# A change to a kernel

A Trainium2 kernel in raw Bass. Each change is traced through the code before it is run; then its result is given, and at the end why.

## The inputs

From the reference program:

~~~python
D_MODEL = 2048
BATCH = 1
SEQ = 256
DEPTH = 2
D_FOURIER = D_MODEL // 2
FOURIER_GROUPS = 8
FOURIER_GROUP_DIM = D_FOURIER // FOURIER_GROUPS
V_HEAD_DIM = 128
D_ATTN = D_MODEL // 2
N_HEADS = D_ATTN // V_HEAD_DIM
QK_NOPE_DIM = 128
QK_ROPE_DIM = 64
QK_HEAD_DIM = QK_NOPE_DIM + QK_ROPE_DIM
Q_LORA_RANK = D_MODEL // 4
KV_LORA_RANK = D_MODEL // 8
D_MIX = D_FOURIER + D_ATTN
IN_SPLITS = (D_FOURIER, D_FOURIER, Q_LORA_RANK, KV_LORA_RANK, QK_ROPE_DIM, D_ATTN)
D_IN = sum(IN_SPLITS)
ROPE_THETA = 10000.0
Q_BLOCK = 128
NORM_EPS = 1e-6
DEEPNORM_ALPHA = (2 * DEPTH) ** 0.25
DEEPNORM_BETA = (8 * DEPTH) ** -0.25
EPS = 1e-6
POOL_WINDOWS = (2, 4, 8, 16)
POOL_GROUPS = len(POOL_WINDOWS)
POOL_WIDTH = D_MODEL // 2
POOL_GC = POOL_WIDTH // POOL_GROUPS
DSA_HEADS = 16
DSA_HEAD_DIM = 64
DSA_WIDTH = DSA_HEADS * DSA_HEAD_DIM
IDX_HEADS = 16
IDX_DIM = 64
DSA_MAX_TOPK = 256
SWA_Q_HEADS = 32
SWA_KV_HEADS = 4
SWA_HEAD_DIM = 64
SWA_WIDTH = SWA_Q_HEADS * SWA_HEAD_DIM
def setup_inputs(seed=0):
    out = dict(first_inputs(seed))
    for name, value in second_inputs(seed + 1).items():
        if name != "x":
            out[name + "_2"] = value
    return out
def setup_inputs(seed=0):
    import zlib
    import numpy as np
    out = dict(_drawn_inputs(seed))
    spreads = {}
    factors = {'b_ada': 4.751,
     'q_norm': 8.0,
     'w_q_b': 3.031,
     'kv_norm': 8.0,
     'even_norm_2': 3.85,
     'even_pool_scale_2': 8.0,
     'even_q_gain_2': 8.0,
     'even_k_gain_2': 8.0,
     'odd_norm_2': 8.0,
     'odd_q_gain_2': 8.0,
     'odd_k_gain_2': 8.0,
     'odd_sinks_2': 34.63}
    for name, (base, spread) in spreads.items():
        noise = np.random.default_rng([zlib.crc32(name.encode()), seed]).standard_normal(out[name].shape)
        drawn = base * np.exp(spread * noise) if base else spread * noise
        out[name] = jnp.asarray(drawn.astype(out[name].dtype))
    for name, factor in factors.items():
        out[name] = (out[name] * factor).astype(out[name].dtype)
    return out
~~~

## The kernel

This version passes the check below. Parts that the changes do not touch are left out, as marked.

~~~python
import math
from collections import Counter
from contextlib import ExitStack
import numpy as np
import concourse.bass as bass
from concourse import mybir
F32 = mybir.dt.float32
F32R = mybir.dt.float32r
I32 = mybir.dt.int32
ALU = mybir.AluOpType
ACT = mybir.ActivationFunctionType
AX = mybir.AxisListType
D = 2048
S = 256
KT = D // 128
# ... lines 16 to 20 left out
SC = 1.0 / math.sqrt(192.0)
NSTG = 5
# ... lines 23 to 32 left out
PLACE = dict(qn=16, kvn=24, ps=28, en=36, on=52, even_q_gain_2=68, even_k_gain_2=69, odd_q_gain_2=70, odd_k_gain_2=71)
NV = 72
class Free:
    def __init__(self, bufs):
        self.free = [(b, ()) for b in bufs]
    def get(self):
        return self.free.pop(0)
    def put(self, b, *signals):
        self.free.append((b, signals))
class Plan:
    def __init__(self):
# ... lines 44 to 46 left out
        self.jobs = []
        self.banks = Free([0, 1])
# ... lines 49 to 52 left out
        self.stgs = Free(range(NSTG))
        self.accs = Free([0, 1])
# ... lines 55 to 60 left out
        self.h = [None] * KT
        self.z = [None] * KT
        self.y = [None] * KT
        self.half = {}
        self.x = {}
        self.mod = {}
# ... lines 67 to 72 left out
    def tick(self, name, by=1):
        self.count[name] += by
        return (name, self.count[name])
    def step(self, kind, **s):
        self.order.append((kind, s))
        return s
# ... lines 79 to 83 left out
    def start(self, gen):
        self.queued.append(gen)
    def round(self):
        while self.queued and len(self.active) < WINDOW:
            self.active.append(self.queued.pop(0))
# ... lines 89 to 96 left out
    def take(self, bufs):
        while not bufs.free:
            yield
        return bufs.get()
    def now(self, bufs):
        while not bufs.free:
            self.round()
        return bufs.get()
# ... lines 105 to 110 left out
    def prep(self, job):
        slot, free = self.stgs.get()
        job["slot"] = slot
        ld = self.tick(f"landed{slot}", 16 * len(job["src"]))
        job["ld"] = ld
        self.step("load", slot=slot, src=job["src"], free=free)
        if job["mode"] == "split":
            hi, hfree = self.his.get()
            lo, lfree = self.los.get()
            job["hi"], job["lo"] = hi, lo
            a, b = self.tick("hi"), self.tick("lo")
            self.step("split", slot=slot, n=job["n"], hi=hi, lo=lo, ld=ld, hfree=hfree, lfree=lfree, hi_done=a)
            self.stgs.put(slot, b)
            job["split"] = b
        elif job["mode"] == "ada":
            job["dve"](job)
    def run(self):
        n = len(self.jobs)
        for i in range(n + AHEAD):
            if i < n:
                self.prep(self.jobs[i])
            if i >= AHEAD:
                j = self.jobs[i - AHEAD]
                if j.get("pre"):
                    j["pre"]()
                if j.get("mm"):
# ... lines 137 to 143 stand in the diff
        g = {}
        n = sum(c[2] for c in cols)
        for q in range(8):
            src, at = [], 0
            for (w, c0, m) in cols:
                src.append((at, m, w, 2 * q, c0))
                at += m
            def body(job, q=q):
                if q == 0:
                    g["pair"], g["free"] = self.pairs.get()
                tok = self.tick("mm")
                self.step("mm", q=q, pair=g["pair"], free=g["free"] if q == 0 else (), split=job["split"],
                          hi=job["hi"], lo=job["lo"], units=units, h=[self.h[2 * q], self.h[2 * q + 1]])
                self.his.put(job["hi"], tok)
                self.los.put(job["lo"], tok)
                g["mm"] = tok
                self.mm_last = tok
            def done():
                free = post(g["pair"], g["mm"])
# ... lines 163 to 166 left out
            self.jobs.append(dict(mode="split", src=src, n=n, mm=body, pre=pre if q == 0 else late if q == 3 else None,
                                  post=done if q == 7 else None))
    def direct(self, nk, src, units, base, post, Tk, pre=None):
        g = {}
        nq = nk // 2
        for q in range(nq):
            def body(job, q=q):
                free = ()
                if q == 0:
                    g["pair"], free = self.pairs.get()
                tok = self.tick("mm")
                self.step("direct", q=q, nk=nk, pair=g["pair"], free=free, ld=job["ld"], lat=Tk["lat"], slot=job["slot"],
                          units=units, base=base)
                self.stgs.put(job["slot"], tok)
                g["mm"] = tok
            def done():
                free = post(g["pair"], g["mm"])
                self.pair_put(g["pair"], *free)
            self.jobs.append(dict(mode="raw", src=src(q), n=src(q)[0][1], mm=body, pre=pre if q == 0 else None,
                                  post=done if q == nq - 1 else None))
    def ada(self, l, c0, n):
        st, out = {}, []
        per = 1024 // n
        for q in range(KT // per):
            def body(job, q=q):
                free = ()
                if q == 0:
                    st["a"], free = self.accs.get()
                    st["t"] = [None, None]
                prev = list(st["t"])
                for i in range(per):
                    st["t"][i] = self.tick("ada")
                self.step("ada", slot=job["slot"], per=per, n=n, q=q, a=st["a"], free=free, prev=prev, ld=job["ld"])
                self.stgs.put(job["slot"], st["t"][per - 1])
            def fin():
                f = c0 // 128
                acc = st["t"][per - 1]
                mm = None
                if c0 < 2 * D:
                    b, fr = self.now(self.banks)
                    mm = self.tick("ada_mm")
                    u = self.tick("mod")
                    self.step("ada_col", bank=b, free=fr, n=n, per=per, a=st["a"], acc=acc, mm=mm, f=f, o=48 * l + f,
                              add=c0 >= D, mod_free=self.mod_free)
                    for g in range(n // 512):
                        self.mod[l, c0 // 512 + g] = u
                    self.banks.put(b, u)
                else:
                    for g in range(n // 512):
                        b, fr = self.now(self.banks)
                        mm, u = self.tick("ada_mm"), self.tick("gate_row")
                        gg = c0 // 512 + g - 8
                        self.step("ada_row", bank=b, free=fr, n=n, per=per, a=st["a"], acc=acc, mm=mm, g=g, gg=gg,
                                  r=48 * l + f + 4 * g, gate_free=self.gate_free[gg])
                        self.gate[gg] = u
                        self.banks.put(b, u)
# ... lines 223 to 228 stand in the diff
            b, fr = self.now(self.banks)
            mm = self.tick("tr_mm")
            i, ifree = self.now(self.tmps)
            a, hh, c = self.tick("tr_even" if q % 2 == 0 else "tr_odd"), self.tick("h_hi"), self.tick("h_lo")
            need = [t for k in (2 * q, 2 * q + 1) for t in (self.mod[l, 4 + k // 4], self.mod[l, k // 4])] if how == "mod" else []
            self.step("trans", q=q, how=how, bank=b, free=fr, src=toks, mm=mm, tmp=i, tfree=ifree, need=need, aff=a,
                      hh=hh, h_free=self.h_free)
            self.banks.put(b, a)
# ... lines 237 to 243 left out
    def mod_h(self, l, toks, qs=range(8)):
        self.transposed("mod", l, toks, qs)
        self.mod_free = self.h[KT - 1]
# ... lines 247 to 251 left out
    def post_norm(self, l):
        s = dict(l=l, ln=self.ln, x=self.x[1, 3], mv=self.small(4), v=self.small(2), y=self.small(2), t=self.small(2), tmp=[])
# ... lines 254 to 256 left out
        if l == 1:
            for t in range(2):
                for g in range(4):
                    i, ifree = self.now(self.tmps)
                    sq = self.tick("sumsq")
                    s["tmp"].append((i, ifree))
# ... lines 263 to 267 left out
    def gate_post(self, blocks):
        def post(pair, mm):
            if blocks[-1] == KT - 1:
# ... lines 271 to 273 left out
        def gate(pair, mm):
            free = []
            for j in range(2):
                b0 = blocks[2 * j]
                self.drain(lambda: self.z[b0] is not None and self.z[b0 + 1] is not None)
                i, ifree = self.now(self.tmps)
                th, pr, y = self.tick("gate_tanh"), self.tick("gate_in"), self.tick("gate_y")
                self.step("gate", b0=b0, tmp=i, tfree=ifree, pair=pair, j=j, mm=mm, th=th, pr=pr, z=[self.z[b0], self.z[b0 + 1]])
                free.append(pr)
# ... lines 283 to 285 left out
        return post
# ... lines 287 to 293 left out
    def y_rest(self):
# ... lines 295 to 298 left out
        for k in range(KT):
            self.z[k] = None
    def out_post(self, l, g):
        def post(pair, mm):
            free = []
            for t in range(2):
                a = self.tick("out_in")
                free.append(a)
                s = dict(l=l, g=g, t=t, pair=pair, mm=mm)
                if l < 2:
                    i, ifree = self.now(self.tmps)
                    x, st = self.tick("out_x"), self.tick("out_stat")
# ... lines 311 to 313 left out
                    self.x[t, g] = st
                elif l == 2:
                    i, ifree = self.now(self.tmps)
# ... lines 317 to 324 left out
        return post
# ... lines 326 to 334 left out
    def mla(self, l):
# ... lines 336 to 341 left out
        def raw_post(first, n):
            def post(pair, mm):
# ... lines 344 to 398 left out
        def u_post(j):
            def post(pair, mm):
# ... lines 401 to 442 left out
        def q_post(g):
            def post(pair, mm):
# ... lines 445 to 458 left out
        def kv_post(g):
            def post(pair, mm):
# ... lines 461 to 517 left out
        b, fr = yield from self.take(self.banks)
        mm = self.tick("sm_mm")
# ... lines 520 to 536 left out
        b, fr = yield from self.take(self.banks)
        mm = self.tick("smt_mm")
# ... lines 539 to 547 left out
        b, fr = yield from self.take(self.banks)
        mm = self.tick("sv_mm")
# ... lines 550 to 559 left out
        b, fr = yield from self.take(self.banks)
        mm = None
# ... lines 562 to 584 left out
    def k_norm(self, parts, sq, raw, gq, gk, Tk, second=False):
# ... lines 586 to 614 left out
    def even(self):
# ... lines 616 to 623 left out
        def iq_post(j):
            def post(pair, mm):
# ... lines 626 to 676 left out
        def q_post(j):
            def post(pair, mm):
# ... lines 679 to 681 left out
                self.step("iq_out", pair=pair, mm=mm, dst=Q2 + 4 * j * S, free=tuple(arf), sig="q2_out")
                return [a]
            return post
        for j in range(2):
            self.group([(w, 2048 + j * 512, 512)], A4, q_post(j))
        def p_post(j):
            def post(pair, mm):
                free = [x for f in self.accs.free for x in f[1]]
# ... lines 690 to 695 left out
            return post
# ... lines 697 to 716 left out
        for j in range(2):
            self.group([(w, j * 512, 512)], B2, p_post(j), pre=q_rinv if j == 0 else None)
# ... lines 719 to 723 left out
    def odd(self):
# ... lines 725 to 746 left out
        def q_post(j):
            def post(pair, mm):
# ... lines 749 to 751 left out
                self.step("iq_out", pair=pair, mm=mm, dst=IQ + 4 * j * S, free=tuple(arf), sig="q3_out")
# ... lines 753 to 755 left out
            return post
# ... lines 757 to 766 left out
    def interleave(self, n0, extra, n1, some):
        body = self.jobs[n0:]
        del self.jobs[n0:]
        out, e = [], 0
        for i, j in enumerate(body):
            due = some * (i + 1) / n1 if i < n1 else some + (len(extra) - some) * (i + 1 - n1) / (len(body) - n1)
            while e < len(extra) and e < due:
                out.append(extra[e])
                e += 1
            out.append(j)
        out += extra[e:]
        self.jobs.extend(out)
    def lead(self, pre, layer):
        n = len(self.jobs)
        begin = layer()
        def both():
            pre()
            begin()
        self.jobs[n]["pre"] = both
        return n
    def whole(self):
        self.banks.get()
        self.banks.put(0, ("ca", 1))
        begin0 = self.mla(0)
        first, rest = self.jobs[0:24], self.jobs[24:]
        del self.jobs[:]
# ... lines 793 to 799 stand in the diff
            if not held:
                self.jobs.extend(more)
            if q == 4:
                break
            def pre0(q=q):
                self.mod_h(0, tk0, (2 * q, 2 * q + 1))
                if q == 0:
                    begin0()
                if q == 3:
                    self.zw = self.h[KT - 1]
            first[2 * q]["pre"] = pre0
            held = [first[8 * g + 2 * q + i] for g in range(3) for i in range(2)]
        def setup_bias():
            b, fr = self.banks.get()
            self.step("bias", bank=b, free=fr)
            self.banks.put(b, self.tick("bias"))
        def setup():
            b1, f1 = self.banks.get()
            self.banks.put(b1, self.tick("vec"))
            b2, f2 = self.banks.get()
            self.banks.put(b2, self.tick("buckets"))
            b3, f3 = self.banks.get()
            self.banks.put(b3, self.tick("angle"))
# ... lines 823 to 829 stand in the diff
        ex = []
        for c0 in (2 * D, 2 * D + 1024):
            ex += self.ada(0, c0, 1024)
        for c0 in (0, 1024, D, D + 1024):
            ex += self.ada(1, c0, 1024)
        self.interleave(n0, ex, 52, 74)
        def pre1():
            tk, _, _ = self.post_norm(0)
            t2 = self.ln_to_h(tk[1])
            self.mod_h(1, t2)
            self.zw = self.h[KT - 1]
# ... lines 841 to 843 left out
        for c0 in (2 * D, 2 * D + 1024):
            ex += self.ada(1, c0, 1024)
        self.interleave(n1 + 4, ex, 72, 32)
        def pre2():
            tk, ss, st = self.post_norm(1)
            self.rms_to_h(st, ss, "en")
            self.zw = self.h[KT - 1]
        self.lead(pre2, self.even)
        self.w_out(2, "even_w_out")
        def pre3():
# ... lines 854 to 856 left out
            self.zw = self.h[KT - 1]
# ... lines 858 to 862 left out
def unit(kind, bk, off, c0, n=128, t=0):
    return dict(kind=kind, bk=bk, off=off, c0=c0, n=n, t=t)
# ... lines 865 to 868 left out
class Queue:
    def __init__(self, eng):
        self.eng, self.passed = eng, {}
    def wait_ge(self, signal):
        if signal is None:
            return
        name, v = signal
        if self.passed.get(name, 0) < v:
            self.passed[name] = v
            self.eng.wait_ge(SEM[name], v)
    def wait_all(self, signals):
        for s in signals:
            self.wait_ge(s)
SEM = {}
def build(nc, A):
    with ExitStack() as ctx:
        def sb(name, shape, dt=F32):
            return ctx.enter_context(nc.sbuf_tensor(name, shape, dt))
# ... lines 887 to 893 stand in the diff
            SEM[n] = ctx.enter_context(nc.semaphore(n))
        stg = [sb(f"stg{i}", [128, 2, 512]) for i in range(NSTG)]
        whi = [sb(f"whi{i}", [128, 2, 512], F32R) for i in range(NSPLIT)]
        wlo = [sb(f"wlo{i}", [128, 2, 512], F32R) for i in range(NSPLIT)]
        X = sb("X", [128, 2, D])
        Hh = sb("Hh", [128, KT, S], F32R)
        Hl = sb("Hl", [128, KT, S], F32R)
        Z = sb("Z", [128, KT, S])
        GT = sb("GT", [128, D])
        AC = sb("AC", [128, D])
# ... lines 904 to 909 stand in the diff
        SWP = sb("SWP", [128, 128])
        HLF = sb("HLF", [128, 192])
        TRI = sb("TRI", [128, 128])
        COS = sb("COS", [128, S])
        SIN = sb("SIN", [128, S])
        CSS = sb("CSS", [128, 2, 256])
        CF = sb("CF", [128, 2, 128])
        ROWS = sb("ROWS", [80, 128])
        VEC = sb("VEC", [128, 80])
        BRW = sb("BRW", [96, 128])
        BCL = sb("BCL", [128, 96])
        CA = sb("CA", [128, 16])
        MOD = sb("MOD", [128, 32])
        IB = sb("IB", [128, 3])
        INVF, BLK = IB[:, 0:1], IB[:, 1:3]
# ... lines 925 to 932 left out
        scr = nc.dram_tensor("r_scratch", [32, 384], F32, kind="Internal").ap()
# ... lines 934 to 949 left out
        def acc_of(s, i):
            return AC[:, s["a"] * 1024 + i * s["n"]:s["a"] * 1024 + (i + 1) * s["n"]]
        def staged(s, i):
            t = stg[s["slot"]]
            return t[:, i, :] if s["per"] == 2 else t[:, :, :].rearrange("p k n -> p (k n)")
        def pbuf(i):
            return RX[:, 0:512] if i == 2 else ar(PP + 512 * i, 512)
        def rbuf(i):
            return RX[:, 384 * (i - 2):384 * (i - 1)] if i > 1 else ar(RR + 384 * i, 384)
# ... lines 959 to 971 left out
        def upper(h):
            return slice(64 * (h % 2), 64 * (h % 2) + 64)
        const, vec, rope_tab = ("const_landed", 144), ("vec", 1), ("rope_tab", 2)
        c_in = ("c_landed", 32)
        def sync(e):
# ... lines 977 to 981 left out
            for kind, s in plan.order:
                if kind == "load":
                    slot = s["slot"]
                    q.wait_all(s["free"])
                    for (at, n, w, k, c0) in s["src"]:
                        if n <= 512:
                            dst = stg[slot][:, :, at:at + n]
                            src = weights[w][k * 128:(k + 2) * 128, c0:c0 + n].rearrange("(k p) n -> p k n", p=128)
                        else:
                            dst = stg[slot][:, :, :].rearrange("p k n -> p (k n)")
                            src = weights[w][k * 128:(k + 1) * 128, c0:c0 + n]
                        e.dma_start(dst, src).then_inc(SEM[f"landed{slot}"], 16)
            q.wait_ge(("out_landed", 128))
            q.wait_ge(("scr_landed", 16))
        def gpsimd(e):
            q = Queue(e)
            e.dma_start(BRW[:, :], A["b_ada"].rearrange("l (b p) -> (l b) p", p=128)).then_inc(SEM["brw_landed"], 16)
            for dst, src in (
# ... lines 1000 to 1002 left out
                    (AR[0:32, 0:384], cst[0:32, 4224:4608]), (ONE[:, :], cst[:, 4608:4736])):
                e.dma_start(dst, src).then_inc(SEM["const_landed"], 16)
            for place, n, src in (("qn", 8, A["q_norm"]), ("kvn", 4, A["kv_norm"]), ("ps", 8, A["even_pool_scale_2"]),
                                  ("en", 16, A["even_norm_2"]), ("on", 16, A["odd_norm_2"])):
                at = PLACE[place]
                e.dma_start(ROWS[at:at + n, :], src.rearrange("l (b p) -> (l b) p", p=128)).then_inc(SEM["rows_landed"], 16)
            for name in ("even_q_gain_2", "even_k_gain_2", "odd_q_gain_2", "odd_k_gain_2"):
                at = PLACE[name]
                for h in range(2):
                    src = cst[0:1, 4608:4672] if name.startswith("even") and h == 0 else A[name]
                    e.dma_start(ROWS[at:at + 1, 64 * h:64 * h + 64], src).then_inc(SEM["rows_landed"], 16)
# ... lines 1014 to 1016 left out
            def toeplitz(dst, h0, n):
                src = bass.AP(scr.tensor, h0 * 384, [[1, 128], [384, n], [1, 256]])
                e.dma_start(dst.rearrange("p (h j) -> p h j", h=n), src).then_inc(SEM["toep_landed"], 16)
            for kind, s in plan.order:
                if kind == "setup":
                    q.wait_ge(("buckets", 1))
                    e.dma_start(scr, AR[0:32, 896:1280]).then_inc(SEM["scr_landed"], 16)
# ... lines 1024 to 1027 left out
                elif kind == "ln_load":
                    q.wait_ge(s["scores"])
                    for o, v in ((0, A["ln_g"]), (D, A["ln_b"])):
                        src = bass.AP(v.tensor, s["l"] * D, [[0, 128], [1, D]])
                        e.dma_start(ar(o, D), src).then_inc(SEM["ln_landed"], 16)
                elif kind == "even_begin":
# ... lines 1034 to 1038 left out
                    q.wait_ge(("scr_landed", 16))
                    toeplitz(ar(T0, 4096), 0, 16)
                elif kind == "odd_begin":
# ... lines 1042 to 1047 left out
                    for h in range(32):
# ... lines 1049 to 1051 left out
                        e.tensor_tensor(t, t, ar(WM, 256), ALU.add).then_inc(SEM["toep_masked"], 1)
                elif kind == "out" and s["l"] == 3:
                    t, cs = s["t"], slice(s["g"] * 512, (s["g"] + 1) * 512)
                    q.wait_ge(s["done"])
                    e.dma_start(A["out"][0, t * 128:(t + 1) * 128, cs], X[:, t, cs]).then_inc(SEM["out_landed"], 16)
        def tensor(e):
            q = Queue(e)
            q.wait_ge(c_in)
            e.transpose(PB[0][:, 0:16], ROWS[0:16, :], IDN[0:16, 0:16]).then_inc(SEM["c_mm"], 1)
            def mm(out, l, r, start, stop):
                return e.matmul(out, l, r, start=start, stop=stop, skip_group_check=True)
            for kind, s in plan.order:
                if "bank" in s and kind != "setup":
                    B = PB[s["bank"]]
                if kind == "mm":
                    q.wait_all(s["free"])
                    q.wait_ge(s["split"])
                    H, L = whi[s["hi"]], wlo[s["lo"]]
                    ins = None
                    for kk in range(2):
# ... lines 1072 to 1074 left out
                        for u in s["units"]:
                            b = PM[2 * s["pair"] + u["bk"]]
                            first = k == 0 and u["bk"] not in opened
                            opened.add(u["bk"])
                            wh, wl = (W[:, kk, u["c0"]:u["c0"] + u["n"]] for W in (H, L))
                            if u["kind"] == "A":
# ... lines 1081 to 1083 left out
                                ins = mm(out, wl, Hh[:, k, :], False, k == KT - 1)
                            else:
                                out = b[:, u["off"]:u["off"] + u["n"]]
                                tk = slice(u["t"] * 128, u["t"] * 128 + 128)
                                mm(out, Hh[:, k, tk], wh, first, False)
                                mm(out, Hh[:, k, tk], wl, False, False)
                                ins = mm(out, Hl[:, k, tk], wh, False, k == KT - 1)
                    ins.then_inc(SEM["mm"], 1)
                elif kind == "direct":
                    q.wait_all(s["free"])
                    q.wait_ge(s["ld"])
                    q.wait_ge(s["lat"])
                    W = stg[s["slot"]]
                    ins = None
                    for kk in range(2):
                        k = 2 * s["q"] + kk
                        opened = set()
                        for u in s["units"]:
                            b = PM[2 * s["pair"] + u["bk"]]
                            first = k == 0 and u["bk"] not in opened
                            opened.add(u["bk"])
                            x = ar(LAT + (s["base"] + k) * S, S)
                            a = W[:, kk, u["c0"]:u["c0"] + 128]
                            if u["kind"] == "A":
                                ins = mm(b[:, u["off"]:u["off"] + S], a, x, first, k == s["nk"] - 1)
                            else:
                                a = bass.AP(a.tensor, a.offset, [list(a.ap[0]), [256, 2], [1, 128]])
# ... lines 1111 to 1116 stand in the diff
                    q.wait_ge(const)
                    nb, per = s["n"] // 128, s["per"]
                    for j in range(nb):
                        for m in range(per):
                            ins = mm(B[:, j:j + 1], acc_of(s, m)[:, j * 128:(j + 1) * 128], ONE[:, 0:1],
                                     j == 0 and m == 0, m == per - 1)
                    ins.then_inc(SEM["ada_mm"], 1)
                elif kind == "ada_row":
                    q.wait_all(s["free"])
                    q.wait_ge(s["acc"])
                    q.wait_ge(const)
                    g = s["g"]
                    for m in range(s["per"]):
                        mm(B[:, :], ONE[:, :], acc_of(s, m)[:, g * 512:(g + 1) * 512], m == 0, False)
# ... lines 1131 to 1134 left out
                    ins.then_inc(SEM["ada_mm"], 1)
                elif kind == "bias":
# ... lines 1137 to 1140 left out
                elif kind == "setup":
# ... lines 1142 to 1144 left out
                    e.transpose(b1[:, 0:NV], ROWS[0:NV, :], IDN[0:NV, 0:NV]).then_inc(SEM["set_mm"], 1)
                    q.wait_all(s["free"][1])
                    q.wait_ge(("rel_landed", 32))
                    q.wait_ge(const)
                    e.matmul(b2[0:32, 0:384], AR[0:32, 384:416], AR[0:32, 0:384], start=True, stop=True).then_inc(SEM["set_mm"], 1)
                    q.wait_all(s["free"][2])
                    q.wait_ge(("rope_arg", 1))
                    e.matmul(b3[:, 0:S], ONE[0:1, :], AR[0:1, 1280:1536], start=True, stop=True).then_inc(SEM["set_mm"], 1)
                elif kind == "trans":
                    q.wait_all(s["free"])
                    q.wait_ge(c_in)
                    for kk in range(2):
                        for t in range(2):
                            k = 2 * s["q"] + kk
                            q.wait_ge(s["src"][t])
# ... lines 1160 to 1162 left out
                elif kind == "rope_mm":
                    q.wait_ge(s["x"])
                    q.wait_ge(const)
                    q.wait_all(s["free"])
                    e.matmul(B[:, 0:S], ROT[:, :], ar(s["dst"], S), start=True, stop=True).then_inc(SEM["rope_mm"], 1)
                elif kind == "lat_sum":
                    q.wait_all(s["free"])
                    q.wait_ge(const)
                    n = 0
                    for (first, nb, col) in ((0, 4, 0), (4, 2, 2)):
                        for t in range(2):
                            for k in range(nb):
                                q.wait_ge(s["sq"][first + k])
                                ins = mm(B[:, col + t:col + t + 1], ar(SQ + (first + k) * S + t * 128, 128), ONE[:, 0:1],
# ... lines 1177 to 1179 left out
                elif kind == "lat_bc":
                    q.wait_ge(s["d"])
                    e.matmul(B[:, :], ONE[:, :], TMP[s["tmp"]][:, :], start=True, stop=True).then_inc(SEM["lat_bc"], 1)
                elif kind == "fs_mm":
                    q.wait_ge(s["u"])
                    q.wait_all(s["free"])
                    q.wait_ge(const)
# ... lines 1187 to 1189 left out
                elif kind == "fc_mm":
                    q.wait_ge(s["fs"])
                    q.wait_all(s["free"])
                    T = pbuf(s["buf"])
                    for t, o in enumerate((slice(0, 129), slice(129, 256))):
# ... lines 1195 to 1266 left out
                elif kind == "qsum":
                    q.wait_ge(s["a"])
                    q.wait_ge(const)
                    q.wait_all(s["free"])
                    k, nb = s["k"], s["nb"]
                    for t in range(2):
                        o = t * 2 * nb + 2 * k
                        ins = mm(B[:, o:o + 2], ar(SQ2 + s["buf"] * 512 + t * 128, 128), BLK, k == 0 and t == 0, k == nb - 1 and t == 1)
# ... lines 1275 to 1302 left out
                elif kind == "kn_sum":
                    q.wait_ge(s["sq"])
                    q.wait_ge(const)
                    q.wait_all(s["free"])
                    for t in range(2):
                        ins = mm(B[:, 2 * t:2 * t + 2], ar(SQ2 + s["so"] + t * 128, 128), BLK, t == 0, True)
# ... lines 1309 to 1318 left out
        def scalar(e):
            q = Queue(e)
            q.wait_ge(("c_mm", 1))
            e.activation(CA[:, :], PB[0][:, 0:16], ACT.Tanh, scale=0.5).then_inc(SEM["c_tanh"], 1)
            def act(out, x, f=ACT.Copy, **k):
                return e.activation(out, x, f, **k)
            for kind, s in plan.order:
                if "bank" in s and kind != "setup":
                    B = PB[s["bank"]]
                if "pair" in s:
                    P0, P1 = PM[2 * s["pair"]], PM[2 * s["pair"] + 1]
                if kind == "split":
                    q.wait_ge(s["ld"])
# ... lines 1332 to 1337 stand in the diff
                    gg = s["gg"]
                    act(GT[:, gg * 512:(gg + 1) * 512], B[:, :]).then_inc(SEM["gate_row"], 1)
                elif kind == "setup":
                    for n, T in enumerate((SIN, COS)):
                        q.wait_ge(("rope_arg", 2 + n))
                        act(T[:, :], T[:, :], ACT.Sin).then_inc(SEM["rope_tab"], 1)
                elif kind == "trans":
                    if s["q"] % 2:
# ... lines 1346 to 1348 left out
                        for kk in range(2):
                            k = 2 * s["q"] + kk
                            out, pin = TMP[s["tmp"]][:, kk * S:(kk + 1) * S], B[:, kk * S:(kk + 1) * S]
                            if s["how"] == "mod":
                                ins = act(out, pin, ACT.Identity, bias=MOD[:, k:k + 1], scale=MOD[:, 16 + k:17 + k])
# ... lines 1354 to 1361 left out
                elif kind == "ln":
# ... lines 1363 to 1365 left out
                    act(XN[:, 1, :], X[:, 1, :], ACT.Identity, bias=sm(s["nb"], 1), scale=sm(y, 1)).then_inc(SEM["xn1"], 1)
# ... lines 1367 to 1382 left out
                elif kind == "y_split":
                    sl = slice(2 * s["q"], 2 * s["q"] + 2)
# ... lines 1385 to 1393 left out
                elif kind == "raw_out":
                    q.wait_ge(s["raw"])
# ... lines 1396 to 1431 left out
                elif kind == "exp":
                    q.wait_ge(s["nmx"])
                    q.wait_all(s["bfree"])
                    for t in range(2):
                        ins = act(pbuf(s["buf"])[:, t * S:(t + 1) * S], B[:, t * S:(t + 1) * S], ACT.Exp,
                                  bias=sm(s["nm"] + t, 1), scale=SC, accum_out=sm(s["ss"] + t, 1))
# ... lines 1438 to 1446 left out
                elif kind == "sm_exp":
                    q.wait_ge(s["nmx"])
                    L = rbuf(s["buf"])
                    for (o, n, t) in ((0, 128, 0), (128, 256, 1)):
                        ins = act(L[:, o:o + n], L[:, o:o + n], ACT.Exp, bias=sm(s["nm"] + t, 1), accum_out=sm(s["ss"] + t, 1))
                    if s["layer"] == "odd":
                        h = s["h"]
                        ins = act(sm(s["es"], 2), sm(s["nm"], 2), ACT.Exp, bias=SNK[:, h:h + 1])
# ... lines 1455 to 1463 left out
                elif kind == "qsq":
                    q.wait_ge(s["q"])
                    q.wait_all(s["bfree"])
                    act(ar(SQ2 + s["buf"] * 512, S), ar(s["src"], S), ACT.Square).then_inc(SEM["qsq"], 1)
                elif kind == "iq_out":
                    q.wait_ge(s["mm"])
                    q.wait_all(s["free"])
                    for m in range(2):
                        act(ar(s["dst"] + 2 * m * S, 512), (P0, P1)[m][:, :]).then_inc(SEM[s["sig"]], 1)
# ... lines 1473 to 1482 left out
                elif kind == "p_out":
                    q.wait_ge(s["mm"])
                    q.wait_all(s["free"])
                    dst = AC[:, s["j"] * 1024:(s["j"] + 1) * 1024].rearrange("p (g t n) -> p g t n", g=2, t=2)
                    for t in range(2):
                        ins = act(dst[:, :, t, :], (P0, P1)[t][:, :].rearrange("p (g n) -> p g n", g=2))
# ... lines 1489 to 1506 left out
        def vector(e):
            q = Queue(e)
            own = [0]
            def seen(ins):
                own[0] += 1
                ins.then_inc(SEM["ve"], 1)
                return ("ve", own[0])
            def stt(out, in0, scalar, in1, op0, op1):
                return e.scalar_tensor_tensor(out=out, in0=in0, scalar=scalar, in1=in1, op0=op0, op1=op1)
            def rsqrt(v, y, t, ready, last="ve"):
                q.wait_ge(ready)
                a = seen(e.tensor_scalar(y.bitcast(I32), v.bitcast(I32), -0.5, 1597463007.0, ALU.mult, ALU.add))
                for i in range(3):
                    q.wait_ge(a)
                    a = seen(e.tensor_tensor(t, y, y, ALU.mult))
                    q.wait_ge(a)
                    a = seen(stt(t, t, -0.5, v, ALU.mult, ALU.mult))
                    q.wait_ge(a)
                    ins = stt(y, t, 1.5, y, ALU.add, ALU.mult)
                    if i == 2 and last != "ve":
                        ins.then_inc(SEM[last], 1)
# ... lines 1528 to 1537 stand in the diff
                e.tensor_copy(VEC[:, 0:NV], b1[:, 0:NV]).then_inc(SEM["vec"], 1)
                q.wait_ge(("pos_landed", 16))
                e.tensor_copy(AR[0:1, 1280:1536], AR[0:1, 512:768].bitcast(I32)).then_inc(SEM["rope_arg"], 1)
                q.wait_ge(("set_mm", 2))
                e.tensor_copy(AR[0:32, 896:1280], b2[0:32, 0:384]).then_inc(SEM["buckets"], 1)
                q.wait_ge(("set_mm", 3))
                q.wait_ge(const)
                e.tensor_scalar(ar(1536, S), b3[:, 0:S], INVF, None, ALU.mult).then_inc(SEM["angle"], 1)
                MAGIC = 12582912.0
                C1, C2 = 6.28125, 0.0019340515136718750
                C3 = 2 * math.pi - C1 - C2
                for n, (dst, shift) in enumerate(((SIN, 0.0), (COS, 0.25))):
                    q.wait_ge(("angle", 1))
                    a = seen(e.tensor_scalar(ar(2048, S), ar(1536, S), 1 / (2 * math.pi), shift, ALU.mult, ALU.add))
                    q.wait_ge(a)
                    a = seen(e.tensor_scalar(ar(2048, S), ar(2048, S), MAGIC, MAGIC, ALU.add, ALU.subtract))
                    q.wait_ge(a)
                    a = seen(stt(ar(2304, S), ar(2048, S), -C1, ar(1536, S), ALU.mult, ALU.add))
                    for c in (C2, C3):
                        q.wait_ge(a)
                        a = seen(stt(ar(2304, S), ar(2048, S), -c, ar(2304, S), ALU.mult, ALU.add))
                    q.wait_ge(a)
                    a = seen(e.tensor_scalar(dst[:, :], ar(2304, S), 2 * math.pi * shift, 3.1415925, ALU.add, ALU.min))
                    q.wait_ge(a)
                    e.tensor_scalar(dst[:, :], dst[:, :], -3.1415925, None, ALU.max).then_inc(SEM["rope_arg"], 1)
            def meanvar(s, last, ready):
                mv, v = sm(s["mv"], 4), sm(s["v"], 2)
                q.wait_ge(ready)
                for t in range(2):
                    a = seen(e.bn_aggr(mv[:, 2 * t:2 * t + 2], STA[:, t, :, :]))
                q.wait_ge(a)
                a = seen(e.tensor_scalar(v, mv[:, 1::2], EPS, None, ALU.add))
                return rsqrt(v, sm(s["y"], 2), sm(s["t"], 2), a, last)
            for kind, s in plan.order:
                if "bank" in s and kind != "setup":
# ... lines 1573 to 1575 left out
                if kind == "split":
                    n = s["n"]
                    q.wait_ge(s["hi_done"])
                    q.wait_ge(s["ld"])
                    q.wait_all(s["lfree"])
                    e.tensor_tensor(wlo[s["lo"]][:, :, 0:n], stg[s["slot"]][:, :, 0:n], whi[s["hi"]][:, :, 0:n].bitcast(F32),
                                    ALU.subtract).then_inc(SEM["lo"], 1)
                elif kind == "ada":
                    q.wait_ge(s["ld"])
                    q.wait_ge(("ca", 1))
                    q.wait_all(s["free"])
                    for i in range(s["per"]):
                        k = s["per"] * s["q"] + i
                        if s["q"] == 0:
                            ins = e.tensor_scalar(acc_of(s, i), staged(s, i), CA[:, k:k + 1], None, ALU.mult)
                        else:
# ... lines 1592 to 1597 stand in the diff
                    q.wait_ge(s["mm"])
                    q.wait_ge(("bias", 1))
                    q.wait_ge(s["mod_free"])
                    ins = e.tensor_tensor(dst, B[:, 0:nb], BCL[:, o:o + nb], ALU.add)
                    if s["add"]:
                        q.wait_ge(seen(ins))
                        ins = e.tensor_scalar(dst, dst, 1.0, None, ALU.add)
                    ins.then_inc(SEM["mod"], 1)
                elif kind == "bias":
                    q.wait_ge(("bias_mm", 1))
                    e.tensor_copy(BCL[:, :], B[:, 0:96]).then_inc(SEM["bias"], 1)
                elif kind == "setup":
                    setup(s)
                elif kind == "trans":
                    T = TMP[s["tmp"]]
                    if s["q"] % 2 == 0:
# ... lines 1614 to 1616 left out
                        for kk in range(2):
                            k = 2 * s["q"] + kk
                            out, pin = T[:, kk * S:(kk + 1) * S], B[:, kk * S:(kk + 1) * S]
                            if s["how"] == "mod":
                                ins = e.tensor_scalar(out, pin, MOD[:, 16 + k:17 + k], MOD[:, k:k + 1], ALU.mult, ALU.add)
# ... lines 1622 to 1626 left out
                    sl = slice(2 * s["q"], 2 * s["q"] + 2)
# ... lines 1628 to 1631 left out
                elif kind == "ln":
                    q.wait_ge(s["x"])
                    for t in range(2):
                        for g in range(4):
                            a = seen(e.bn_stats(STA[:, t, g, :], X[:, t, g * 512:(g + 1) * 512]))
# ... lines 1637 to 1642 left out
                elif kind == "rms":
# ... lines 1644 to 1646 left out
                    a = seen(e.tensor_reduce(v, two(ss), AX.X, ALU.add))
                    q.wait_ge(a)
                    a = seen(e.tensor_scalar(v, v, 1.0 / D, EPS, ALU.mult, ALU.add))
# ... lines 1650 to 1653 left out
                elif kind == "post_norm":
# ... lines 1655 to 1657 left out
                    for t in range(2):
                        q.wait_ge(a)
                        b = seen(stt(X[:, t, :], X[:, t, :], mv[:, 2 * t:2 * t + 1], ar(0, D), ALU.subtract, ALU.mult))
                        q.wait_ge(b)
                        stt(X[:, t, :], X[:, t, :], y[:, t:t + 1], ar(D, D), ALU.mult, ALU.add).then_inc(SEM["post_norm"], 1)
                elif kind == "gate":
# ... lines 1664 to 1666 left out
                    stt(T[:, :], T[:, :], 1.0, pb[:, :], ALU.add, ALU.mult).then_inc(SEM["gate_in"], 1)
# ... lines 1668 to 1670 left out
                elif kind == "y_split":
                    sl = slice(2 * s["q"], 2 * s["q"] + 2)
# ... lines 1673 to 1676 left out
                elif kind == "out":
# ... lines 1678 to 1680 left out
                    if s["l"] < 2:
                        T = TMP[s["tmp"]]
# ... lines 1683 to 1687 left out
                        stt(x, x, ALPHA, T[:, :], ALU.mult, ALU.add).then_inc(SEM["out_x"], 1)
                        q.wait_ge(s["sum"])
                        e.bn_stats(STA[:, t, g, :], x).then_inc(SEM["out_stat"], 1)
                    else:
                        e.tensor_tensor(x, pb[:, :], x, ALU.add).then_inc(SEM["out_in"], 1)
                elif kind == "raw_out":
# ... lines 1694 to 1696 left out
                    e.tensor_copy(ar(RAW + s["o"], S), (P0, P1)[b // 2][:, (b % 2) * S:(b % 2 + 1) * S]).then_inc(SEM["raw"], 1)
                elif kind == "rope":
                    T, dst = TMP[s["tmp"]], ar(s["dst"], S)
                    q.wait_ge(s["mm"])
                    q.wait_ge(rope_tab)
                    q.wait_all(s["tfree"])
                    e.tensor_tensor(T[:, 0:S], B[:, 0:S], SIN[:, :], ALU.mult).then_inc(SEM["rope_sin"], 1)
                    a = seen(e.tensor_tensor(dst, dst, COS[:, :], ALU.mult))
                    q.wait_ge(s["sin"])
                    q.wait_ge(a)
                    e.tensor_tensor(dst, dst, T[:, 0:S], ALU.add).then_inc(SEM["rope"], 1)
                elif kind == "lat_y":
                    v = sm(s["v"], 4)
                    q.wait_ge(s["mm"])
                    seen(e.tensor_scalar(v[:, 0:2], B[:, 0:2], 1.0 / 512, EPS, ALU.mult, ALU.add))
                    a = seen(e.tensor_scalar(v[:, 2:4], B[:, 2:4], 1.0 / 256, EPS, ALU.mult, ALU.add))
                    rsqrt(v, sm(s["y"], 4), sm(s["t"], 4), a, "lat_y")
                elif kind == "lat_diag":
                    y = sm(s["y"], 4)
                    q.wait_ge(s["ry"])
                    q.wait_ge(const)
# ... lines 1718 to 1721 left out
                elif kind == "lat":
                    q.wait_ge(s["mm"])
                    q.wait_ge(vec)
                    for k in range(6):
                        g = PLACE["qn"] + 4 * s["l"] + k if k < 4 else PLACE["kvn"] + 2 * s["l"] + k - 4
                        o = 0 if k < 4 else S
                        q.wait_ge(s["raw"][k])
                        ins = stt(ar(LAT + k * S, S), ar(RAW + k * S, S), VEC[:, g:g + 1], B[:, o:o + S], ALU.mult, ALU.mult)
                    ins.then_inc(SEM["lat"], 1)
                elif kind == "fw":
# ... lines 1732 to 1735 left out
                    e.tensor_tensor(Z[:, g, 1:128], Z[:, g, 1:128], B[:, 129:256], ALU.add).then_inc(SEM["fw_z"], 1)
# ... lines 1737 to 1799 left out
                elif kind == "rinv_in":
                    n, v = s["n"], s["v"]
                    q.wait_ge(s["mm"])
                    e.tensor_scalar(RIW[:, v:v + n], B[:, 0:n], 1.0 / 64, EPS, ALU.mult, ALU.add).then_inc(SEM["rinv_in"], 1)
# ... lines 1804 to 1810 left out
                elif kind == "kn_diag":
# ... lines 1812 to 1819 left out
                    q.wait_ge(const)
# ... lines 1821 to 1824 left out
                elif kind == "kn":
                    k, g1, g2 = ar(s["ko"], S), s["g1"], s["g2"]
                    q.wait_ge(s["mm"])
                    q.wait_ge(s["raw"])
# ... lines 1829 to 1855 left out
                elif kind == "top_tri":
                    q.wait_ge(s["last"])
                    q.wait_ge(const)
# ... lines 1859 to 1868 left out
                elif kind == "mask":
# ... lines 1870 to 1873 left out
                    e.tensor_tensor(ar(MSK + 256, 128), ar(MSK + 256, 128), TRI[:, :], ALU.add).then_inc(SEM["mask"], 1)
# ... lines 1875 to 1964 left out
~~~

## The check

Each version is built for the chip and then run in the instruction-level simulator with its race detector on. The run must end, and the outputs must be finite and agree with the reference within bounds. A version can fail by a data race, a semaphore race, a deadlock, NaN or inf, wrong values, a read of memory that it has not written, or a refusal by the build. The simulator fills memory that was never written with NaN and refuses most reads of bytes that still belong to an earlier tile.

## Change 1, to the kernel above

~~~diff
--- before.py
+++ after.py
@@ -137,7 +137,7 @@
                     j["mm"](j)
                 if j.get("post"):
                     j["post"]()
-                if j["mode"] != "ada":
+                if j["mode"] in ("split", "raw"):
                     self.round()
                     self.round()
     def group(self, cols, units, post, pre=None, late=None):
@@ -223,6 +223,37 @@
                 self.accs.put(st["a"], mm)
             src = (0, n, f"w_ada{l}", per * q, c0)
             out.append(dict(mode="ada", src=[src], n=n, dve=body, post=fin if q == KT // per - 1 else None))
+        return out
+    def ada_pe(self, g):
+        st, out = {}, []
+        for q in range(KT // 2):
+            for half in range(2):
+                def body(job, q=q, half=half):
+                    if half == 0:
+                        st["shift"] = job
+                        if q == 0:
+                            st["bank"], st["free"] = self.now(self.banks)
+                        return
+                    other = st["shift"]
+                    mm = self.tick("adap_mm")
+                    self.step("adap", q=q, bank=st["bank"], free=st["free"] if q == 0 else (),
+                              slots=[other["slot"], job["slot"]], ld=[other["ld"], job["ld"]])
+                    self.stgs.put(other["slot"], mm)
+                    self.stgs.put(job["slot"], mm)
+                    st["mm"] = mm
+                def fin():
+                    a, afree = self.accs.get()
+                    ev = self.tick("adap_out")
+                    self.step("adap_out", bank=st["bank"], mm=st["mm"], a=a, free=afree)
+                    self.banks.put(st["bank"], ev)
+                    b, fr = self.now(self.banks)
+                    mm, u = self.tick("ada_mm"), self.tick("mod")
+                    self.step("adap_col", bank=b, free=fr, a=a, ev=ev, mm=mm, f=4 * g)
+                    self.banks.put(b, u)
+                    self.accs.put(a, mm)
+                    self.mod[0, g] = self.mod[0, 4 + g] = u
+                src = (0, 512, "w_ada0", 2 * q, half * D + g * 512)
+                out.append(dict(mode="pe", src=[src], n=512, mm=body, post=fin if q == KT // 2 - 1 and half else None))
         return out
     def transposed(self, how, l, toks, qs=range(8)):
         for q in qs:
@@ -793,7 +824,7 @@
         tk0 = self.ln_to_h(("x_landed", 32))
         held = []
         for q in range(5):
-            more = self.ada(0, q * 512, 512) + self.ada(0, D + q * 512, 512) if q < 4 else []
+            more = self.ada_pe(q) if q < 4 else []
             for i, j in enumerate(held):
                 self.jobs.append(j)
                 self.jobs.extend(more[i * 16 // 6:(i + 1) * 16 // 6])
@@ -823,7 +854,7 @@
             self.step("setup", bank=[b1, b2, b3], free=[f1, f2, f3])
             self.ar = (("scr_landed", 16), ("rope_tab", 2))
         self.jobs[6]["pre"] = setup_bias
-        self.jobs[12]["pre"] = setup
+        self.jobs[14]["pre"] = setup
         n0 = len(self.jobs)
         self.jobs.extend(rest)
         self.w_out(0, "w_out0")
@@ -887,7 +918,7 @@
         plan = Plan().whole()
         names = sorted(plan.count)
         names += ["x_landed", "c_landed", "const_landed", "brw_landed", "rows_landed", "pos_landed", "rel_landed",
-                  "scr_landed", "out_landed", "c_mm", "c_tanh", "c_act", "ca", "set_mm", "rope_arg", "rope_tab",
+                  "scr_landed", "out_landed", "c_mm", "c_tanh", "c_act", "ca", "cz", "set_mm", "rope_arg", "rope_tab",
                   "bias_mm", "ve", "ae"]
         SEM.clear()
         for n in names:
@@ -904,6 +935,7 @@
         TMP = [sb(f"TMP{i}", [128, 512]) for i in range(2)]
         AR = sb("AR", [128, 14080])
         RX = sb("RX", [128, 768])
+        CZ = RX[:, 0:512].rearrange("p (k n) -> p k n", k=16)
         IDN = sb("IDN", [128, 128])
         ONE = sb("ONE", [128, 128])
         ROT = sb("ROT", [128, 128])
@@ -1111,6 +1143,28 @@
                                 ins = mm(b[:, u["off"]:u["off"] + 256], x[:, u["t"] * 128:u["t"] * 128 + 128], a,
                                          first, k == s["nk"] - 1)
                     ins.then_inc(SEM["mm"], 1)
+                elif kind == "adap":
+                    q.wait_all(s["free"])
+                    q.wait_ge(("cz", 1))
+                    for half in range(2):
+                        q.wait_ge(s["ld"][half])
+                    for i in range(2):
+                        k = 2 * s["q"] + i
+                        for half in range(2):
+                            o = 64 * half + 32 * i
+                            ins = mm(B[o:o + 32, :], CZ[:, k, :], stg[s["slots"][half]][:, i, :], s["q"] == 0, s["q"] == KT // 2 - 1)
+                    ins.then_inc(SEM["adap_mm"], 1)
+                elif kind == "adap_col":
+                    q.wait_all(s["free"])
+                    q.wait_ge(s["ev"])
+                    q.wait_ge(const)
+                    x = acc_of(dict(a=s["a"], n=512), 0)
+                    for half in range(2):
+                        r = slice(64 * half, 64 * half + 64)
+                        for j in range(4):
+                            o = 4 * half + j
+                            ins = mm(B[:, o:o + 1], x[r, j * 128:(j + 1) * 128], ONE[r, 0:1], o == 0, True)
+                    ins.then_inc(SEM["ada_mm"], 1)
                 elif kind == "ada_col":
                     q.wait_all(s["free"])
                     q.wait_ge(s["acc"])
@@ -1332,6 +1386,10 @@
                     q.wait_all(s["hfree"])
                     n = s["n"]
                     act(whi[s["hi"]][:, :, 0:n], stg[s["slot"]][:, :, 0:n]).then_inc(SEM["hi"], 1)
+                elif kind == "adap_out":
+                    q.wait_ge(s["mm"])
+                    q.wait_all(s["free"])
+                    act(acc_of(dict(a=s["a"], n=512), 0), B[:, :]).then_inc(SEM["adap_out"], 1)
                 elif kind == "ada_row":
                     q.wait_ge(s["mm"])
                     q.wait_ge(s["gate_free"])
@@ -1528,10 +1586,14 @@
                         return None
                     a = seen(ins)
                 return a
+            z = seen(e.memset(CZ[:, :, :], 0.0))
             q.wait_ge(("c_tanh", 1))
             a = seen(stt(CA[:, :], CA[:, :], 1.0, PB[0][:, 0:16], ALU.add, ALU.mult))
             q.wait_ge(a)
             e.tensor_scalar(CA[:, :], CA[:, :], 0.5, None, ALU.mult).then_inc(SEM["ca"], 1)
+            q.wait_ge(z)
+            q.wait_ge(("ca", 1))
+            e.tensor_copy(CZ[:, :, 0], CA[:, :]).then_inc(SEM["cz"], 1)
             def setup(s):
                 b1, b2, b3 = (PB[b] for b in s["bank"])
                 q.wait_ge(("set_mm", 1))
@@ -1592,6 +1654,15 @@
                             q.wait_ge(s["prev"][i])
                             ins = stt(acc_of(s, i), staged(s, i), CA[:, k:k + 1], acc_of(s, i), ALU.mult, ALU.add)
                         ins.then_inc(SEM["ada"], 1)
+                elif kind == "adap_col":
+                    f = s["f"]
+                    q.wait_ge(s["mm"])
+                    q.wait_ge(("bias", 1))
+                    e.tensor_tensor(MOD[:, f:f + 4], B[:, 0:4], BCL[:, f:f + 4], ALU.add)
+                    dst = MOD[:, 16 + f:20 + f]
+                    a = seen(e.tensor_tensor(dst, B[:, 4:8], BCL[:, 16 + f:20 + f], ALU.add))
+                    q.wait_ge(a)
+                    e.tensor_scalar(dst, dst, 1.0, None, ALU.add).then_inc(SEM["mod"], 1)
                 elif kind == "ada_col":
                     nb, f, o = s["n"] // 128, s["f"], s["o"]
                     dst = MOD[:, f:f + nb]
~~~

### Trace

1. The hunks in order.
- `run`: rounds only for modes "split" and "raw".
- `ada_pe(g)`: 16 jobs per g, slots from `stgs`, one bank held, one `accs` half, ticks `adap_mm`, `adap_out`, `ada_mm`, `mod`.
- `whole`: `ada_pe(q)` replaces two `ada` lists; `setup` goes from job 12 to job 14.
- Semaphore `cz` is new; `CZ` is a view of `RX[:, 0:512]`, shaped [128, 16, 32].
- Tensor: `adap` and `adap_col`. Scalar: `adap_out`. Vector: memset and fill of `CZ`, then `adap_col` into `MOD`.

2. Job counts. Before, `ada(0, .., 512)` had per = 2 and 8 jobs, twice, so 16. Now KT // 2 = 8 values of q times two halves is 16. The split `i * 16 // 6` gives 0, 2, 5, 8, 10, 13, 16, so all 16 are still placed. A split job can fall between half 0 and half 1 (after 5 and after 13); `st["shift"]` keeps the half-0 job, so the pairing survives. Modes are now "split", "raw", "ada" and "pe", so the new test leaves out "ada" as before and "pe" too.

3. Who writes `CZ` before the first read? The vector queue writes all 512 columns with zero (signal z), waits z and ("ca", 1), then copies the 16 `CA` values into column 0 and raises `cz` to 1. `adap` waits ("cz", 1). Every byte that `CZ[:, k, :]` reads is written under that name, and the memset to copy overlap has its wait.

4. Can a user of `RX` overwrite `CZ` too early? `pbuf(2)` and `rbuf(2)`, `rbuf(3)` lie there. The first three groups end at jobs 8g + 7, held at q = 3 and appended at q = 4, after all `adap` jobs. Posts that feed Fourier and attention work carry an `mm` token from later matmuls; the Trainium skill states that matmuls complete in program order, so those tokens cover the `CZ` reads. The bodies that pick the buffers are left out. Nothing printed writes `RX` sooner.

5. Stage slots. A "pe" job takes a slot in `prep`, and both slots of a pair return at half 1. When a half-1 job is still unrun, AHEAD + 1 slots may be out, and one more is popped: AHEAD + 2 against `NSTG = 5`. That needs AHEAD of at most 3. The raw path allows 4. The value of AHEAD is left out, so no failure can be shown. Signals are safe: `free` of a reload is an `adap_mm` of an earlier plan step, and each half waits its own `ld`.

6. Banks. `whole` pops 0 and puts it back with ("ca", 1), so the list is [1, 0]. Job 0 takes bank 1 and holds it. At job 6 `setup_bias` gets bank 0. At job 14 `setup` gets bank 0 three times, with free signals bias, ("vec", 1) and ("buckets", 1). Does sharing one bank deadlock? Tensor transposes, waits vec, which vector raises after set_mm 1; then waits buckets, raised after set_mm 2; then the third product. Each wait is met by an earlier line, so no cycle. At job 15 `fin` returns bank 1 with `ev` first, then takes bank 0 with ("angle", 1). `adap_col` waits that. For g = 1 to 3 the bank is taken after held[0], whose `pre0` has finished its transposes; only one other bank is then left for generators, and `fin` puts before it asks.

7. The `adap` product. k = 2q + i and o = 64 * half + 32 * i, so outputs start at 0, 64, 32, 96, each 32 partitions by 512 fp32, one whole bank. At q = 0 each quadrant gets `start` once; the Trainium skill's PSUM page says the clear covers the bank on the quadrants written, so the four groups do not clear each other. At q = 4 quadrant 32 adds k = 9 for half 0; at q = 7 quadrant 96 adds k = 15 for half 1. Load source rows are (2q, 2q + 1), matching `stg[..][:, i, :]`. Row o holds the sum, the other 31 rows hold exact zeros. All 128 rows are written before `adap_out`, which waits `mm`.

8. `adap_out` writes `AC[:, a * 1024:a * 1024 + 512]` after `afree`, an `ada_mm` of the previous reader. `adap_col` waits `ev`, `fr` and const. For half 0 it sums rows 0 to 63 (even plus odd k), for half 1 rows 64 to 127. Column o = 0 starts the bank; columns 1 to 7 find clear bits and overwrite. Values are right: shift in 0 to 3, scale in 4 to 7.

9. Do the row halves collide? Columns 0 to 3 contract over partitions 0 to 63, columns 4 to 7 over 64 to 127, all into the same bank and quadrants with no wait between. The Trainium skill's PSUM page warns that different row tiles must not write one bank at the same time. Nothing printed separates o = 3 from o = 4. The columns are disjoint, so in bytes there is no overlap, and both are on one in-order queue; a detector that tracks bytes and queue order has nothing to report. It stays the riskiest point on silicon.

10. `MOD`. `adap_col` waits mm and ("bias", 1); bias is at job 6, the first use at job 15, so the vector queue reaches bias first. Columns f to f + 3 and 16 + f to 19 + f match c0 // 128 for both halves and BCL offsets with l = 0. The scale add has `q.wait_ge(a)` before the + 1. `mod_free` is not waited, but `mod_h` for q reads only columns 4q to 4q + 3 and 16 above, disjoint from g = q + 1. The first add carries no increment; it precedes the `mod` increment on the strict FIFO vector queue.

11. Moving `setup` to job 14 keeps it before job 16, where `pre0(0)` and `begin0` run, so `self.ar` is set in time.

12. Weighing. Values, bits, banks and signals close. Left open are the unseen AHEAD against five slots, and the row halves in one bank. The riskiest new access is `CZ` inside `RX`, closed by the group `mm` tokens after the last `adap`. A pass is the forecast, with the bank sharing as the chief doubt.

Verdict before the run: it passes the check (chance of passing: 66 in 100).

### Result

The version failed with a data race.

~~~text
PsumBankConflict: PSUM bank conflict (core 0): PE WRITE(PB0) and the earlier PE WRITE(PB0) both use PSUM bank 4, partitions 0-31, and nothing orders them: the earlier instruction is PE instruction #41 and engine PE is only synchronized with PE instructions through #37. PSUM collision: two Tensor Engine matmuls from different row tiles (stationary operands at SBUF partitions 0 and 64, tiling mode 64x128) write the same PSUM bank quadrant (partitions 0-127 and 0-127) without ordering. The PE array runs different row tiles of one tiling mode concurrently; on trn2 this is NRT error 1004 (PSUM_COLLISION) at 4 or more fp32 columns per matmul and silently wrong sums at 1-2 columns.
Prior Instruction I-8498 :  PE Matmult out=[dt.float32@PB0_set+3:[[512, 128], [1, 1]]] in=[dt.float32@ONE_set:[[128, 64], [1, 1]], dt.float32@AC_set+384:[[2048, 64], [1, 128]]] start_tensor_calc=False stop_tensor_calc=True tile_size=(64, 128) tile_position=(0, 0) 
Current Instruction I-8499 :  PE Matmult out=[dt.float32@PB0_set+4:[[512, 128], [1, 1]]] in=[dt.float32@ONE_set+8192:[[128, 64], [1, 1]], dt.float32@AC_set+131072:[[2048, 64], [1, 128]]] start_tensor_calc=False stop_tensor_calc=True tile_size=(64, 128) tile_position=(64, 0) 
~~~

## Trying a fix

Step 9 found it: I-8498 is o = 3 of `adap_col`, on `AC` and `ONE` rows 0 to 63, and I-8499 is o = 4, on rows 64 to 127. Both write `PB0`, bank 4, and PE #41 is unsynchronized. Queue order is not enough; half 1 must wait for half 0's completion.

~~~diff
--- before.py
+++ after.py
@@ -249,5 +249,5 @@
                     b, fr = self.now(self.banks)
                     mm, u = self.tick("ada_mm"), self.tick("mod")
-                    self.step("adap_col", bank=b, free=fr, a=a, ev=ev, mm=mm, f=4 * g)
+                    self.step("adap_col", bank=b, free=fr, a=a, ev=ev, mm=mm, f=4 * g, low=self.tick("adap_half"))
                     self.banks.put(b, u)
                     self.accs.put(a, mm)
@@ -1162,7 +1162,11 @@
                     for half in range(2):
                         r = slice(64 * half, 64 * half + 64)
+                        if half:
+                            q.wait_ge(s["low"])
                         for j in range(4):
                             o = 4 * half + j
                             ins = mm(B[:, o:o + 1], x[r, j * 128:(j + 1) * 128], ONE[r, 0:1], o == 0, True)
+                        if half == 0:
+                            ins.then_inc(SEM["adap_half"], 1)
                     ins.then_inc(SEM["ada_mm"], 1)
                 elif kind == "ada_col":
~~~

The increment sits on o = 3, and o = 4 waits for it, so all four lower matmuls finish first in each of the four groups. The signal is raised earlier on the same queue, so no cycle arises. `names` takes the new semaphore from `plan.count`; one more semaphore is the small cost. The `adap` products use all 128 rows and need no such wait. A later fault behind the first, in `RX` or the left-out bodies, is the remaining doubt. Chance of passing: 83 in 100.

The patched version passed the check.

The run confirms that the wait on `adap_half` ends the conflict and that no other fault stops the check; the patched version was not run on a chip. It cures the fault and gives up only the overlap of the two halves. "Half 1 must wait" is too strong: separate banks would also remove the collision, and so would one row tile over all 128 partitions whose right-hand column is zero on the other half's rows. No other printed place needs the same mend.

## Why change 1 failed

The rule that decides the case is that two matmuls from different row tiles of one tiling mode may not write one PSUM bank and quadrant unordered. It comes from the message and from the PSUM page that step 9 cites; disjoint columns do not help.

Before the change these sums went through `ada_col`, whose `acc_of(s, m)` and `ONE[:, 0:1]` span all 128 partitions, so only one row tile wrote the bank. A chip would be harmed too (not run): at one column per matmul the sums are silently wrong.

The trace in hindsight. Step 9 went wrong, and step 12 carried it into the forecast. Step 9 had both the pair and the page's warning. It then assumed without checking that "a detector that tracks bytes and queue order has nothing to report". The PSUM page it cited measures wrong sums for such pairs at 1-2 columns, so queue order between two TensorE instructions is no cover across row tiles. For the same reason step 8's "Values are right" is too strong.

Step 12 left the row halves open and called "the bank sharing" the chief doubt, yet it also wrote that "banks and signals close", named `CZ` inside `RX` as the riskiest new access and forecast a pass. Step 7 did not ask the tile question of `adap`, though its conclusions hold. There the stationary `CZ[:, k, :]` spans 128 partitions and only the output quadrant changes, so these are column tiles, which the page allows in one bank.

To carry over. When a change slices a matmul's contraction rows at different start partitions, check that matmuls from different row tiles of one tiling mode never write the same PSUM bank and quadrant without a wait for the earlier one's completion or an explicit drain between them; same-queue order and disjoint columns do not protect them.
